# A change to a kernel

A Trainium2 kernel in Tile. Each change is traced through the code before it is run; then its result is given, and at the end why.

## The inputs

From the reference program:

~~~python
D_MODEL = 1024
BATCH = 1
SEQ = 512
DEPTH = 1
HEAD_DIM = 64
DILATED_GROUPS = ((128, 1), (512, 4), (2048, 16))
N_DIL = len(DILATED_GROUPS)
HEADS_PER_GROUP = 8
N_ATTN_HEADS = N_DIL * HEADS_PER_GROUP
ATTN_WIDTH = N_ATTN_HEADS * HEAD_DIM
ATTN_OUT_WIDTH = HEADS_PER_GROUP * HEAD_DIM
ATTN_BLOCK = 128
N_REL_BUCKETS = 32
REL_MAX_DISTANCE = 2048
D_INNER = 2 * D_MODEL
SSM_HEAD_DIM = 64
N_SSM_HEADS = D_INNER // SSM_HEAD_DIM
N_SSM_GROUPS = 4
HEADS_PER_SSM_GROUP = N_SSM_HEADS // N_SSM_GROUPS
D_STATE = 128
CONV_WIDTH = 4
SSD_CHUNK = 128
XBC_WIDTH = D_INNER + 2 * N_SSM_GROUPS * D_STATE
N_BRANCHES = 2
D_FF = -(-8 * D_MODEL // (3 * 256)) * 256
IN_PROJ_WIDTH = 3 * ATTN_WIDTH + D_INNER + XBC_WIDTH + N_SSM_HEADS + N_BRANCHES * D_MODEL
EPS = 1e-6
kernel_name = "hybrid_dilated_attn_ssd_gated_block"
_drawn_inputs = setup_inputs
def setup_inputs(seed: int = 0) -> dict:
    key = jax.random.key(seed)
    ks = jax.random.split(key, 20)
    f32 = jnp.float32
    nrm = lambda k, shape, scale: jax.random.normal(k, shape, f32) * scale
    dt0 = jnp.exp(jax.random.uniform(ks[5], (DEPTH, N_SSM_HEADS), f32, math.log(1e-3), math.log(1e-1)))
    return {
        "x": nrm(ks[0], (BATCH, SEQ, D_MODEL), 1.0),
        "norm1_w": 1.0 + nrm(ks[1], (DEPTH, D_MODEL), 0.02),
        "w_in": nrm(ks[2], (DEPTH, D_MODEL, IN_PROJ_WIDTH), D_MODEL ** -0.5),
        "conv_w": nrm(ks[3], (DEPTH, CONV_WIDTH, XBC_WIDTH), CONV_WIDTH ** -0.5),
        "conv_b": nrm(ks[4], (DEPTH, XBC_WIDTH), 0.02),
        "dt_bias": dt0 + jnp.log(-jnp.expm1(-dt0)),
        "a_log": jnp.log(jax.random.uniform(ks[6], (DEPTH, N_SSM_HEADS), f32, 1.0, 16.0)),
        "d_skip": 1.0 + nrm(ks[7], (DEPTH, N_SSM_HEADS), 0.1),
        "ssm_norm_w": 1.0 + nrm(ks[8], (DEPTH, D_INNER), 0.02),
        "w_attn_branch": nrm(ks[9], (DEPTH, ATTN_OUT_WIDTH, D_MODEL), ATTN_OUT_WIDTH ** -0.5),
        "w_ssm_branch": nrm(ks[10], (DEPTH, D_INNER, D_MODEL), D_INNER ** -0.5),
        "w_out": nrm(ks[11], (DEPTH, D_MODEL, D_MODEL), D_MODEL ** -0.5),
        "norm2_w": 1.0 + nrm(ks[12], (DEPTH, D_MODEL), 0.02),
        "w_ffn_in": nrm(ks[13], (DEPTH, D_MODEL, 2 * D_FF), D_MODEL ** -0.5),
        "w_ffn_out": nrm(ks[14], (DEPTH, D_FF, D_MODEL), D_FF ** -0.5),
        "rel_bias": nrm(ks[15], (N_REL_BUCKETS, N_ATTN_HEADS), 0.5),
        "final_norm_w": 1.0 + nrm(ks[16], (D_MODEL,), 0.02),
    }
def setup_inputs(seed=0):
    import zlib
    import numpy as np
    out = dict(_drawn_inputs(seed))
    spreads = {}
    factors = {'norm1_w': 3.174,
     'conv_b': 3.836,
     'ssm_norm_w': 5.367,
     'norm2_w': 4.333,
     'final_norm_w': 23.35,
     'd_skip': 41.698}
    for name, (base, spread) in spreads.items():
        noise = np.random.default_rng([zlib.crc32(name.encode()), seed]).standard_normal(out[name].shape)
        drawn = base * np.exp(spread * noise) if base else spread * noise
        out[name] = __import__('jax').numpy.asarray(drawn.astype(out[name].dtype))
    for name, factor in factors.items():
        out[name] = (out[name] * factor).astype(out[name].dtype)
    return out
~~~

## The kernel

This version passes the check below. Parts that the changes do not touch are left out, as marked.

~~~python
from contextlib import ExitStack
import numpy as np
import concourse.bass as bass
import concourse.tile as tile
from concourse import mybir
from concourse._compat import with_exitstack
F32 = mybir.dt.float32
F32R = mybir.dt.float32r
AF = mybir.ActivationFunctionType
ALU = mybir.AluOpType
P = 128
S = 512
D = 1024
KD = D // P
NCH = S // P
HEADS = 8
NSH = 32
NG = 4
DFF = 2816
NF = DFF // P
EPS = 1e-6
NEG = -1e30
WARM = 6
Q0, K0, Z0, X0, B0, C0, G0 = 0, 12, 24, 40, 56, 60, 64
LREL = (383, 255, 255)
OREL = (0, 383, 638)
NREL = 893
_c = 0
PRM = {}
# ... lines 30 to 32 left out
NPRM = _c
class Weights:
    def __init__(self, nc, pool, chunks, dma_ahead=2, split_ahead=1):
        self.nc, self.pool, self.chunks = nc, pool, chunks
        self.da, self.sa = dma_ahead, split_ahead
        self.i = self.loaded = self.split = 0
        self.raw, self.parts = {}, {}
    def pieces(self, i, kt):
        return [slice(k, k + 1) for k in range(kt)] if i == 0 else [slice(0, kt)]
    def load(self, ahead=None, between=None):
        while self.loaded < min(len(self.chunks), self.i + (self.da if ahead is None else ahead) + 1):
            i = self.loaded
            src = self.chunks[i]
            kt, n = src.shape[1:]
            t = self.pool.tile([P, KD * P], F32, tag="wraw", name=f"wraw{i}")[:, : kt * n]
            v = t.rearrange("p (k n) -> p k n", n=n)
            for ks in self.pieces(i, kt):
                self.nc.sync.dma_start(v[:, ks, :], src[:, ks, :])
                if between:
                    between.pop(0)()
            self.raw[i] = t
            self.loaded += 1
    def fill(self, ahead=None):
        self.load(ahead)
        while self.split < min(len(self.chunks), self.i + (self.sa if ahead is None else ahead) + 1):
            i = self.split
            kt, n = self.chunks[i].shape[1:]
            r = self.raw.pop(i)
            hi = self.pool.tile([P, KD * P], F32R, tag="whi", name=f"whi{i}")[:, : kt * n]
            lo = self.pool.tile([P, KD * P], F32R, tag="wlo", name=f"wlo{i}")[:, : kt * n]
            for ks in self.pieces(i, kt):
                cs = slice(ks.start * n, ks.stop * n)
                self.nc.scalar.activation(hi[:, cs], r[:, cs], AF.Copy)
                self.nc.vector.tensor_sub(lo[:, cs], r[:, cs], hi[:, cs])
            self.parts[i] = tuple(t.rearrange("p (k n) -> p k n", n=n) for t in (hi, lo)) + (kt,)
            self.split += 1
    def next(self):
        self.fill()
        p = self.parts.pop(self.i)
        self.i += 1
        return p
@with_exitstack
def trunk(ctx: ExitStack, tc: tile.TileContext, xT, w_in, w_v, w_dt, w_attn, w_ssm, w_out, w_fi, w_fo,
          prm_d, relb_d, ident_d, tri_d, sid_d, oneh_d, outT, dbg=None):
    nc = tc.nc
    ev, act, gp, pe = nc.vector, nc.scalar, nc.gpsimd, nc.tensor
    def dump(name, t):
        if dbg and name in dbg:
            nc.gpsimd.dma_start(dbg[name], t)
    def mm(out, lhsT, rhs, start=True, stop=True):
        pe.matmul(out, lhsT, rhs, start=start, stop=stop, skip_group_check=True)
    cst = ctx.enter_context(tc.tile_pool(name="cst", bufs=1))
    wp = ctx.enter_context(tc.tile_pool(name="wp", bufs=3))
    psp = ctx.enter_context(tc.tile_pool(name="psp", bufs=5, space=bass.MemoryType.PSUM))
    drm = ctx.enter_context(tc.tile_pool(name="drm", bufs=1, space=bass.MemoryType.DRAM))
    cnt = [0]
    def bank(tag="aux"):
        cnt[0] += 1
        return psp.tile([P, S], F32, tag=tag, name=f"{tag}{cnt[0]}", bufs=4)
    prm = cst.tile([P, NPRM], F32, name="prm")
    ident = cst.tile([P, P], F32, name="ident")
    tri = cst.tile([P, P], F32, name="tri")
    ones = cst.tile([P, P], F32, name="ones")
    mhalf = cst.tile([P, NCH], F32, name="mhalf")
    relb = cst.tile([33, 24], F32, name="relb")
    def par(name, i=0, w=1):
        a = PRM[name][0]
        return prm[:, a + i : a + i + w]
    wst = Weights(nc, wp, _chunk_plan(w_in, w_v, w_attn, w_ssm, w_out, w_fi, w_fo))
    late, quick, slow = [], [], []
    def advance(work):
        while work:
            try:
                next(work[0])
                return
            except StopIteration:
                work.pop(0)
    def hook(end):
        now = late[:]
        del late[:]
        for f in now:
            f()
        for work in list(quick):
            advance(work)
        if end:
            advance(slow)
    def drain():
        while late or any(quick) or slow:
            hook(True)
    def project(ps, rhs, first=True, last=True, at=None):
        h, l, kt = wst.next()
        for k in range(kt):
            xh, xl = rhs[k]
            mm(ps, h[:, k, :], xh, start=first and k == 0, stop=False)
            mm(ps, h[:, k, :], xl, start=False, stop=False)
            mm(ps, l[:, k, :], xh, start=False, stop=last and k == kt - 1)
            if at is not None:
                if k in at:
                    at[k]()
            elif k == 3 and kt == KD:
                hook(False)
        if at is None:
            hook(True)
        return ps
    def split(pool, src, tag, i, tags=None):
        hi = pool.tile([P, S], F32R, tag=f"{tag}h{i}", name=f"{tag}h{i}_{cnt[0]}")
        lo = pool.tile([P, S], F32R, tag=f"{tag}l{i}", name=f"{tag}l{i}_{cnt[0]}")
        act.activation(hi, src, AF.Copy)
        ev.tensor_sub(lo, src, hi)
        return hi, lo
    def square_sums(ps, sq, first, last):
        for tt in range(sq.shape[1] // P):
            mm(ps[:, tt * 64 : tt * 64 + 64], sq[:, tt * P : tt * P + P], ones[:, :64], start=first and tt == 0, stop=last)
    def inv_root(pool, ps, nt, n, eps, tag):
        cnt[0] += 1
        v = pool.tile([P, NCH], F32, tag=f"{tag}v", name=f"{tag}v{cnt[0]}")[:, :nt]
        ev.tensor_scalar(v, ps[:, 0 : nt * 64 : 64], 1.0 / n, eps, op0=ALU.mult, op1=ALU.add)
        r = pool.tile([P, NCH], F32, tag=f"{tag}r", name=f"{tag}r{cnt[0]}")[:, :nt]
        gp.tensor_tensor(r, v, mhalf[:, :nt], ALU.pow)
        return r
    def mean_pow(pool, parts, n, eps, tag):
        ps = bank()
        for i, sq in enumerate(parts):
            square_sums(ps, sq, i == 0, i == len(parts) - 1)
        return inv_root(pool, ps, parts[0].shape[1] // P, n, eps, tag)
    def spread(r):
        pb = bank()
        for tt in range(r.shape[1]):
            mm(pb[:, tt * P : tt * P + P], r[:, tt : tt + 1].to_broadcast([P, P]), ident, start=(tt == 0))
        return pb
    def perm(t):
        return t.rearrange("p (i r) -> p r i", r=4)
    def values(ps, g, c, rows, at=None):
        h, l, kt = wst.next()
        for tt in range(NCH):
            for k in range(kt):
                xh, xl = [perm(x)[:, tt, :] if g else x[:, tt * P : tt * P + P] for x in rows[c * kt + k]]
                mm(ps[tt], xh, h[:, k, :], start=(c == 0 and k == 0), stop=False)
                mm(ps[tt], xh, l[:, k, :], start=False, stop=False)
                mm(ps[tt], xl, h[:, k, :], start=False, stop=(c == 3 and k == kt - 1))
            if at is not None:
                if (c, tt) in at:
                    at[c, tt]()
            elif tt % 2:
                hook(tt == 3)
    hcw = cst.tile([P, 96], F32, name="hcw")
    hcb = cst.tile([P, 24], F32, name="hcb")
    dt, la, te, eE = [cst.tile([P, P], F32, name=n) for n in ("dt", "la", "te", "eE")]
    relw = [drm.tile([HEADS, P, LREL[g]], F32, name=f"relw{g}") for g in range(3)]
    la_d = drm.tile([NSH, S], F32, name="la_d")
    v_d = drm.tile([P, NCH, S], F32, name="v_d")
    xn_cm = tc.tile_pool(name="xn", bufs=1, reuse_waits="tile", side="right")
    xnp = xn_cm.__enter__()
    order = tc.manual_schedule(engines={mybir.EngineType.PE, mybir.EngineType.DVE, mybir.EngineType.Activation})
    order.__enter__()
    with tc.tile_pool(name="s0", bufs=1, reuse_waits="tile") as s0:
        xt = [s0.tile([P, S], F32, name=f"x{k}") for k in range(KD)]
        xu = [tuple(s0.tile([P, S], F32R, name=f"xu{n}{k}") for n in "hl") for k in range(KD)]
        v0 = s0.tile([P, NCH, S], F32, name="v0")
        rv = s0.tile([HEADS, NREL], F32, name="rv")
        laf = s0.tile([32, S], F32, name="laf")
        t128 = s0.tile([P, S], F32, name="t128")
        ssum = s0.tile([P, S], F32, name="ssum")
        col = s0.tile([P, 32], F32, name="col")
        v, ab, e, ri, ss, s2, h, dta = [s0.tile([P, P], F32, name=f"c{i}") for i in range(8)]
        wd = s0.tile([P, KD, 32], F32, name="wd")
        sid = s0.tile([P, 64], F32, name="sid")
        oneh = s0.tile([33, NREL], F32, name="oneh")
        rb1 = s0.tile([P, S], F32, name="rb1")
        def load_x(k):
            nc.sync.dma_start(xt[k], xT[k * P : (k + 1) * P, :])
        nc.scalar.dma_start(prm, prm_d)
        wst.load(0, [lambda: load_x(0), lambda: load_x(1)])
        for k in (2, 3):
            load_x(k)
        wst.load(1)
        for k in range(4, KD):
            load_x(k)
        nc.sync.dma_start(wd, w_dt)
        wst.load()
        for t, src in ((ident, ident_d), (sid, sid_d), (relb[:32, :], relb_d), (oneh, oneh_d), (tri, tri_d)):
            nc.gpsimd.dma_start(t, src)
        ev.memset(ones, 1.0)
        ev.memset(mhalf, -0.5)
        ev.memset(col, 0.0)
        ev.memset(col[:, 0:1], 1.0)
        ev.memset(relb[32:33, :], 1.0)
        act.activation(v[:, :NCH], mhalf, AF.Exp)
        pv = [bank("mm") for _ in range(NCH)]
        pq, pd = bank(), bank()
        for i in range(WARM):
            mm(pd[:, :P], ones, ones)
        wst.fill(0)
        sqs = []
        for k in range(KD):
            hi, lo = xu[k]
            act.activation(hi, xt[k], AF.Copy, scale=par("n1", k))
            ev.scalar_tensor_tensor(lo, xt[k], par("n1", k), hi.bitcast(F32), op0=ALU.mult, op1=ALU.subtract)
            q = s0.tile([P, S], F32, name=f"sq1_{k}")
            if k % 2:
                act.activation(q, xt[k], AF.Square)
            else:
                gp.tensor_mul(q, xt[k], xt[k])
            sqs.append(q)
            if k == 2:
                wst.fill(1)
        ev.tensor_scalar(hcw, par("cw", 0, 96), 0.5, None, op0=ALU.mult)
        ev.tensor_scalar(hcb, par("cb", 0, 24), 0.5, None, op0=ALU.mult)
        ev.tensor_mul(wd, wd, par("n1", 0, KD).unsqueeze(2).to_broadcast([P, KD, 32]))
        ch = lambda t: t.rearrange("p (c h) -> p c h", h=32)
        r1 = []
        def rel_rows(g):
            o, n = OREL[g], LREL[g]
            ps = bank()
            mm(ps[:HEADS, :n], relb[:, g * HEADS : (g + 1) * HEADS], oneh[:, o : o + n])
            act.activation(rv[:, o : o + n], ps[:HEADS, :n], AF.Copy)
            nc.sync.dma_start(relw[g], rv[:, o : o + n].unsqueeze(1).to_broadcast([HEADS, P, n]))
        def column_sums():
            for k in range(KD):
                r = slice(32 * (k % 4), 32 * (k % 4) + 32)
                mm(pq[r, :], col, sqs[k], start=(k < 4), stop=(k >= 4))
            act.activation(ssum, pq, AF.Copy)
        def steps():
            for k in range(KD):
                r = slice(32 * (k % 4), 32 * (k % 4) + 32)
                mm(pd[r, :], wd[:, k, :], xt[k], start=(k < 4), stop=(k >= 4))
            act.activation(t128, pd, AF.Copy)
        def first_root():
            ps = bank()
            square_sums(ps, ssum, True, True)
            r1.append(inv_root(s0, ps, NCH, D, EPS, "n1"))
        def steps_by_token():
            pt = bank()
            for c in range(NCH):
                mm(pt[:, c * 64 : c * 64 + 64], t128[:, c * P : c * P + P], sid, start=(c == 0))
            for c in range(NCH):
                ev.scalar_tensor_tensor(v[:, c * 32 : c * 32 + 32], pt[:, c * 64 : c * 64 + 32], r1[0][:, c : c + 1],
                                        par("dtb", 0, 32), op0=ALU.mult, op1=ALU.add)
        def softplus():
            ev.scalar_tensor_tensor(ab, v, -1.0, v, op0=ALU.mult, op1=ALU.max)
            act.activation(e, ab, AF.Exp, scale=-1.0)
            ev.tensor_scalar(v, v, 0.0, None, op0=ALU.max)
            ev.tensor_scalar(ri, e, 2.0, None, op0=ALU.add)
            ev.reciprocal(ri, ri)
            ev.tensor_mul(ss, e, ri)
            ev.tensor_mul(s2, ss, ss)
            ev.tensor_scalar(h, s2, 1.0 / 15, None, op0=ALU.mult)
            for c in (13, 11, 9, 7, 5, 3):
                ev.scalar_tensor_tensor(h, h, 1.0 / c, s2, op0=ALU.add, op1=ALU.mult)
            ev.scalar_tensor_tensor(h, h, 1.0, ss, op0=ALU.add, op1=ALU.mult)
            ev.scalar_tensor_tensor(dt, h, 2.0, v, op0=ALU.mult, op1=ALU.add)
            ax = s0.tile([P, 32], F32, name="ax")
            act.activation(ax, par("alog", 0, 32), AF.Exp)
            ev.scalar_tensor_tensor(ch(dta), ch(dt), -1.0, ax.unsqueeze(1).to_broadcast([P, NCH, 32]), op0=ALU.mult, op1=ALU.mult)
        xn = []
        xm, todo = {}, []
        def normalised(ks):
            for k in ks:
                xm[k] = s0.tile([P, S], F32, tag="xm", name=f"xm{k}", bufs=3)
                ev.scalar_tensor_tensor(xm[k], xt[k], par("n1", k), rb1, op0=ALU.mult, op1=ALU.mult)
                hi = xnp.tile([P, S], F32R, name=f"xnh{k}")
                lo = xnp.tile([P, S], F32R, name=f"xnl{k}")
                xn.append((hi, lo))
                act.activation(hi, xm[k], AF.Copy)
                todo.append(k)
                if len(todo) > 1 or k == KD - 1:
                    for _ in range(len(todo) if k == KD - 1 else 1):
                        i = todo.pop(0)
                        (gp if i % 2 else ev).tensor_sub(xn[i][1], xm[i], xn[i][0])
        def first_rows():
            act.activation(rb1, spread(r1[0]), AF.Copy)
        def keep(tt):
            act.activation(v0[:, tt, :], pv[tt], AF.Copy, scale=r1[0][:, tt : tt + 1])
        def decays():
            pl = bank()
            mm(pl[:, :P], tri, dta)
            mm(pl[:, P : 2 * P], ones, dta, start=False)
            act.activation(la, pl[:, :P], AF.Copy)
            act.activation(eE, pl[:, P : 2 * P], AF.Exp)
            ev.tensor_sub(te, pl[:, P : 2 * P], la)
            act.activation(te, te, AF.Exp)
        def decay_rows():
            pf = bank()
            for c in range(NCH):
                pe.transpose(pf[:32, c * P : c * P + P], la[:, c * 32 : c * 32 + 32], ident)
            act.activation(laf, pf[:32, :], AF.Copy)
            gp.dma_start(la_d, laf)
            dump("dt", dt)
            dump("la", laf)
        at = {(1, 3): column_sums, (2, 0): steps, (2, 1): first_root, (2, 3): steps_by_token, (3, 0): first_rows}
        at[3, 0] = lambda: (first_rows(), normalised(range(0, 2)), keep(0))
        at[3, 1] = lambda: (normalised(range(2, 4)), keep(1))
        at[3, 2] = lambda: (normalised(range(4, 6)), keep(2))
        at[3, 3] = lambda: (normalised(range(6, 8)), keep(3), nc.sync.dma_start(v_d, v0))
        for c in range(NCH):
            values(pv, 0, c, xu, at)
        softplus()
        pb0 = project(bank("mm"), xn, at={1: lambda: rel_rows(0), 3: lambda: rel_rows(1), 6: lambda: rel_rows(2)})
        pc0 = project(bank("mm"), xn, at={1: decays, 6: decay_rows})
    order.__exit__(None, None, None)
    sbr_cm = tc.tile_pool(name="sbr", bufs=1, reuse_waits="tile")
    sbrp = sbr_cm.__enter__()
    holder = {}
    sbr = [None] * KD
    ssm = [None] * 16
    def conv_silu(pool, ps, t, tag, bufs):
        acc = pool.tile([P, S], F32, tag="acc", name=f"acc{t}", bufs=2)
        w = lambda i: par("cw", t * 4 + i)
        act.activation(acc, ps, AF.Identity, bias=hcb[:, t : t + 1], scale=hcw[:, t * 4 + 3 : t * 4 + 4])
        for d in range(1, 4):
            ev.scalar_tensor_tensor(acc[:, d:], ps[:, : S - d], hcw[:, t * 4 + 3 - d : t * 4 + 4 - d], acc[:, d:],
                                    op0=ALU.mult, op1=ALU.add)
        th = pool.tile([P, S], F32, tag="th", name=f"th{t}", bufs=2)
        act.activation(th, acc, AF.Tanh)
        out = pool.tile([P, S], F32, tag=tag, name=f"{tag}_{t}", bufs=bufs)
        ev.scalar_tensor_tensor(out, th, 1.0, acc, op0=ALU.add, op1=ALU.mult)
        return out
    with tc.tile_pool(name="sp", bufs=1, reuse_waits="tile") as sp:
        yg = {}
        zs, xf, xm = {}, {}, {}
        def rows(t):
            lab = sp.tile([P, 2, S], F32, tag="lab", name=f"lab{t}", bufs=2)
            nc.sync.dma_start(lab, la_d[2 * t : 2 * t + 2, :].partition_broadcast(P))
            return lab
        def pair(t, g, Bt, Cf, cbm, lab):
            h0 = 2 * t
            x_tm = xm.pop(t)
            xw = sp.tile([P, 3, 2, 64], F32, tag="xw", name=f"xw{t}", bufs=2)
            de = te.rearrange("p (c h) -> p c h", h=32)[:, 0:3, h0 : h0 + 2]
            ev.tensor_mul(xw, x_tm[:, 0:3, :].rearrange("p c (e d) -> p c e d", e=2), de.unsqueeze(3).to_broadcast([P, 3, 2, 64]))
            a = sp.tile([P, 2, S], F32, tag="a", name=f"a{t}", bufs=2)
            for e in range(2):
# ... lines 365 to 368 left out
            act.activation(a, a, AF.Exp)
            ev.tensor_mul(a, a, cbm.rearrange("p c n -> p (c n)").unsqueeze(1).to_broadcast([P, 2, S]))
            ce = sp.tile([P, 2, S - P], F32, tag="ce", name=f"ce{t}", bufs=2)
            act.activation(ce, lab[:, :, P:], AF.Exp)
            gp.tensor_mul(ce, ce, Cf[:, P:].unsqueeze(1).to_broadcast([P, 2, S - P]))
            yield
            pst = bank()
            for c in range(3):
                mm(pst[:, c * P : c * P + P], Bt[:, c, :], xw[:, c].rearrange("p e d -> p (e d)"), start=(c == 0))
            Sx = sp.tile([P, 3, P], F32, tag="S", name=f"S{t}", bufs=2)
            act.activation(Sx[:, 0, :], pst[:, :P], AF.Copy)
            for c in (1, 2):
                for e in range(2):
                    i = c * 32 + h0 + e
                    ev.scalar_tensor_tensor(Sx[:, c, e * 64 : e * 64 + 64], Sx[:, c - 1, e * 64 : e * 64 + 64], eE[:, i : i + 1],
                                            pst[:, c * P + e * 64 : c * P + e * 64 + 64], op0=ALU.mult, op1=ALU.add)
            yield
            py = bank()
            for e in range(2):
# ... lines 388 to 393 left out
            y = sp.tile([P, S], F32, tag="yg", name=f"yg{t}", bufs=5)
            ev.scalar_tensor_tensor(y, xf.pop(t), par("dsk", t), py, op0=ALU.mult, op1=ALU.add)
            dump(f"y{t}", y)
            gp.tensor_mul(y, y, zs.pop(t))
            yg[t] = y
            if t % 4 == 0:
                yg[g, "s"] = sp.tile([P, S], F32, tag="sqs", name=f"sqs{g}", bufs=1)
                act.activation(yg[g, "s"], y, AF.Square)
            else:
                sq = sp.tile([P, S], F32, tag="sq", name=f"sq{t}", bufs=1)
                act.activation(sq, y, AF.Square)
                gp.tensor_add(yg[g, "s"], yg[g, "s"], sq)
            yield
            if t % 4 == 3:
                quick[1].append(group_end(g))
        def group_end(g):
            r = mean_pow(sp, [yg.pop((g, "s"))], 512, 4.0 * EPS, "gn")
            yield
            pb = spread(r)
            rb = sp.tile([P, S], F32, tag="gnb", name=f"gnb{g}")
            act.activation(rb, pb, AF.Copy)
            yield
            for t in range(4 * g, 4 * g + 4):
                y = yg.pop(t)
                ev.scalar_tensor_tensor(y, y, par("nsw", t), rb, op0=ALU.mult, op1=ALU.mult)
                dump(f"ssm{t}", y)
                cnt[0] += 1
                ssm[t] = split(holder["ssm"], y, "ssm", t % 8)
                if t % 2:
                    yield
        def ssm_half(j, half):
            ps = project(bank("mm"), [ssm[8 * half + i] for i in range(8)])
            if half == 0:
                sbr[j] = sbrp.tile([P, S], F32, name=f"sbr{j}")
                act.activation(sbr[j], ps, AF.Copy)
            else:
                ev.tensor_add(sbr[j], sbr[j], ps)
        def transposed(src, tag, bufs, name, t=None):
            out = sp.tile([P, NCH, P], F32, tag=tag, name=name, bufs=bufs)
            def go():
                pt = bank()
                for c in range(NCH):
                    pe.transpose(pt[:, c * P : c * P + P], src[:, c * P : c * P + P], ident)
                if t is None:
                    act.activation(out, pt.rearrange("p (c n) -> p c n", c=NCH), AF.Copy)
                else:
                    for c in range(NCH):
                        for e in range(2):
                            i = c * 32 + 2 * t + e
                            act.activation(out[:, c, e * 64 : e * 64 + 64], pt[:, c * P + e * 64 : c * P + e * 64 + 64],
                                           AF.Copy, scale=dt[:, i : i + 1])
            late.append(go)
            return out
        ssm_cm = tc.tile_pool(name="ssm", bufs=1, reuse_waits="tile", side="right")
        holder["ssm"] = ssm_cm.__enter__()
        quick += [[], []]
        for g in range(NG):
            ps = project(bank("mm"), xn) if g else pb0
            Bf = conv_silu(sp, ps, 16 + g, "Bf", 1)
            Bt = transposed(Bf, "Bt", 2, f"Bt{g}")
            ps = project(bank("mm"), xn) if g else pc0
            Cf = conv_silu(sp, ps, 20 + g, "Cf", 2)
            cbm = sp.tile([P, NCH, P], F32, tag="cbm", name=f"cbm{g}", bufs=2)
            def scores(Bf=Bf, Cf=Cf, cbm=cbm):
                pc = bank()
                for c in range(NCH):
                    mm(pc[:, c * P : c * P + P], Bf[:, c * P : c * P + P], Cf[:, c * P : c * P + P], start=(c == 0))
                ev.tensor_mul(cbm, pc.rearrange("p (c n) -> p c n", c=NCH), tri.unsqueeze(1).to_broadcast([P, NCH, P]))
            late.append(scores)
            for p in range(4):
                t = 4 * g + p
                ps = project(bank("mm"), xn)
                xf[t] = conv_silu(sp, ps, t, "xf", 3)
                dump(f"xf{t}", xf[t])
                xm[t] = transposed(xf[t], "xm", 3, f"xtm{t}", t)
                lab = rows(t)
                ps = project(bank("mm"), xn)
                th = sp.tile([P, S], F32, tag="th", name=f"thz{t}", bufs=2)
                act.activation(th, ps, AF.Tanh, scale=0.5)
                zs[t] = sp.tile([P, S], F32, tag="zs", name=f"zs{t}", bufs=3)
                ev.scalar_tensor_tensor(zs[t], th, 1.0, ps, op0=ALU.add, op1=ALU.mult)
                quick[0].append(pair(t, g, Bt, Cf, cbm, lab))
            if g == 2:
                for j in range(KD):
                    ssm_half(j, 0)
        pv = [bank("mm") for _ in range(NCH)]
        for c in range(4):
            values(pv, 1, c, xn)
    attn = [None] * 4
    mscr = [drm.tile([S, 2], F32, name=f"mscr{i}") for i in range(4)]
    nscr = [drm.tile([S, 2], F32, name=f"nscr{i}") for i in range(4)]
    dscr = [drm.tile([S, 2], F32, name=f"dscr{i}") for i in range(4)]
    ahl_cm = tc.tile_pool(name="ahl", bufs=1, reuse_waits="tile", side="right")
    with tc.tile_pool(name="ap", bufs=1, reuse_waits="tile") as ap:
        def tl(shape, tag, name, bufs):
            return ap.tile(shape, F32, tag=tag, name=name, bufs=bufs)
        def regular(t):
            return t.rearrange("p (r i) -> p r i", r=4)
        def softmax_pair(hp, q, k):
            nat = lambda d: d.rearrange("(b p) e -> p b e", p=P)
            stp = lambda d: d.rearrange("(i r) e -> i r e", r=4)
            Ls = []
            m0 = tl([P, NCH, 2], "m0", f"m0_{hp}", 2)
            m1 = tl([P, NCH, 2], "m1", f"m1_{hp}", 2)
            for e in range(2):
# ... lines 499 to 501 left out
                T1 = tl([P, 256], "T1", f"T1_{h}", 2)
                skew = lambda g: relw[g][h].rearrange("a b -> (a b)")[127 : 127 + P * (LREL[g] - 1)].rearrange(
                    "(q w) -> q w", w=LREL[g] - 1)
                nc.sync.dma_start(T0, skew(0)[:, :256])
                nc.sync.dma_start(T1[:, :P], skew(1)[:, :P])
                nc.sync.dma_start(T1[:, P:], skew(2)[:, :P])
                L0 = tl([P, 896], "L0", f"L0_{h}", 2)
                L1 = tl([P, 1024], "L1", f"L1_{h}", 2)
# ... lines 510 to 556 left out
            PT = []
            for e in range(2):
                L0, L1 = Ls[e]
                P0 = tl([P, 896], "P0", f"P0_{hp}_{e}", 2)
                P1 = tl([P, 1024], "P1", f"P1_{hp}_{e}", 2)
                for src, dst, n in ((L0, P0, 7), (L1, P1, 8)):
                    for s in range(0, n, 4):
                        m = min(4, n - s)
                        pt = bank()
                        for i in range(m):
                            pe.transpose(pt[:, i * P : i * P + P], src[:, (s + i) * P : (s + i + 1) * P], ident)
                        if s == 0:
                            act.activation(dst[:, : m * P], pt[:, : m * P], AF.Copy)
                        else:
                            ev.tensor_copy(dst[:, s * P : (s + m) * P], pt[:, : m * P])
                PT.append((P0, P1))
                yield
            o0, o1 = bank(), bank()
            for e in range(2):
# ... lines 576 to 578 left out
                for j in range(4):
                    w = 256 if j < 3 else P
                    mm(o0[er, j * P : j * P + w], vt[0][:, j, hc], P0[:, j * 256 : j * 256 + w], start=(j == 0))
                for r in range(4):
                    for g in (1, 2):
                        mm(o1[er, r * P : r * P + P], vt[g][:, r, hc], P1[:, (2 * r + g - 1) * P : (2 * r + g) * P],
                           start=(r == 0 and g == 1))
            rd = tl([P, NCH, 2], "rd", f"rd_{hp}", 2)
# ... lines 587 to 589 left out
            for e in range(2):
                for b in range(4):
                    mm(pr[e * 64 : e * 64 + 64, b * P : b * P + P], rd[:, b, e : e + 1].to_broadcast([P, 64]), ident, start=(b == 0))
            t = tl([P, S], "ot", f"ot{hp}", 2)
            act.activation(perm(t), regular(o1), AF.Copy)
            ev.tensor_add(t, t, o0)
            ev.tensor_mul(t, t, pr)
            dump(f"attn{hp}", t)
            if hp == 0:
                holder["ahl"] = ahl_cm.__enter__()
            attn[hp] = split(holder["ahl"], t, "at", hp)
            yield
        def ttr(out, ps, T, m):
            ev.tensor_tensor_reduce(out, ps, T, 1.0, -3.0e38, op0=ALU.add, op1=ALU.max, accum_out=m)
        vt = [tl([P, NCH, S], f"vt{g}", f"vt{g}", 1) for g in range(3)]
        def keep_values(g):
            for tt in range(NCH):
                act.activation(vt[g][:, tt, :], pv[tt], AF.Copy)
        keep_values(1)
        pv = [bank("mm") for _ in range(NCH)]
        for c in range(4):
            values(pv, 2, c, xn)
        keep_values(2)
        nc.sync.dma_start(vt[0], v_d)
        drain()
        del quick[:]
        for j in range(KD):
            ssm_half(j, 1)
            dump(f"sbr{j}", sbr[j])
        ssm_cm.__exit__(None, None, None)
        for hp in range(4):
            q, k = [], []
            for g in range(3):
                ps = project(bank("mm"), xn)
                t = tl([P, S], f"q{g}", f"q{g}_{hp}", 2)
                if g == 0:
                    act.activation(t, ps, AF.Copy, scale=0.125)
                else:
                    act.activation(regular(t), perm(ps), AF.Copy, scale=0.125)
                q.append(t)
                ps = project(bank("mm"), xn)
                t = tl([P, S], f"k{g}", f"k{g}_{hp}", 2)
                if g == 0:
                    act.activation(t, ps, AF.Copy)
                else:
                    ev.tensor_copy(regular(t), perm(ps))
                k.append(t)
            slow.append(softmax_pair(hp, q, k))
        for j in range(KD):
            ps = project(bank("mm"), xn)
            t = tl([P, S], "ot", f"g1_{j}", 2)
            act.activation(t, ps, AF.Tanh, scale=0.5)
            ev.scalar_tensor_tensor(sbr[j], t, 1.0, sbr[j], op0=ALU.add, op1=ALU.mult)
        drain()
    mg_cm = tc.tile_pool(name="mg", bufs=1, reuse_waits="tile")
    mgp = mg_cm.__enter__()
    merged = []
    for j in range(KD):
        pg = project(bank("mm"), xn)
        th = mgp.tile([P, S], F32, tag="th", name=f"g0_{j}", bufs=2)
        act.activation(th, pg, AF.Tanh, scale=0.5)
        pa = project(bank("mm"), attn)
        ev.scalar_tensor_tensor(th, th, 1.0, pa, op0=ALU.add, op1=ALU.mult)
        ev.tensor_add(th, th, sbr[j])
        dump(f"mg{j}", th)
        merged.append(split(mgp, th, "mg", j))
    ahl_cm.__exit__(None, None, None)
    xn_cm.__exit__(None, None, None)
    hp_ = ctx.enter_context(tc.tile_pool(name="h1", bufs=1, reuse_waits="tile", side="right"))
    h1, h1w = [], []
    h1a = hp_.tile([P, KD, S], F32, name="h1a")
    ssq = None
    for j in range(KD):
        t = h1a[:, j, :]
        nc.scalar.dma_start(t, xT[j * P : (j + 1) * P, :])
        ps = project(bank("mm"), merged)
        ev.scalar_tensor_tensor(t, ps, 0.5, t, op0=ALU.mult, op1=ALU.add)
        dump(f"h1_{j}", t)
        h1.append(t)
        hi = hp_.tile([P, S], F32R, name=f"h1h{j}")
        lo = hp_.tile([P, S], F32R, name=f"h1l{j}")
        act.activation(hi, t, AF.Copy, scale=par("n2", j))
        ev.scalar_tensor_tensor(lo, t, par("n2", j), hi.bitcast(F32), op0=ALU.mult, op1=ALU.subtract)
        h1w.append((hi, lo))
        sq = hp_.tile([P, S], F32, tag="sq", name=f"sq2_{j}", bufs=2)
        act.activation(sq, t, AF.Square)
        if j == 0:
            ssq = hp_.tile([P, S], F32, tag="ssq", name="ssq2")
# ... lines 678 to 682 left out
    fp = ctx.enter_context(tc.tile_pool(name="ffn", bufs=1, reuse_waits="tile"))
    rb2 = fp.tile([P, S], F32, name="rb2")
    def second_norm():
        r = mean_pow(fp, [ssq], D, EPS, "n2")
        late.append(lambda: act.activation(rb2, spread(r), AF.Copy))
# ... lines 688 to 690 left out
    for j in range(NF):
        pg, pu = pend
        gs = fp.tile([P, S], F32, tag="gs", name=f"gs{j}", bufs=2)
        ev.tensor_mul(gs, pg, rb2)
        th = fp.tile([P, S], F32, tag="fth", name=f"fth{j}", bufs=2)
        act.activation(th, gs, AF.Tanh, scale=0.5)
        us = fp.tile([P, S], F32, tag="us", name=f"us{j}", bufs=2)
# ... lines 698 to 704 left out
    for j in range(KD - 1):
        ps = bank("mm")
# ... lines 707 to 709 left out
        ev.scalar_tensor_tensor(t, ps, 0.5, t, op0=ALU.mult, op1=ALU.add)
        sq = hp_.tile([P, S], F32, tag="sq", name=f"sq3_{j}", bufs=2)
        act.activation(sq, t, AF.Square)
        if j == 0:
            ssq = hp_.tile([P, S], F32, tag="ssq", name="ssq3")
# ... lines 715 to 717 left out
        act.activation(t, t, AF.Copy, scale=par("nf", j))
    j = KD - 1
    t = h1[j]
    HS = S // 2
    parts = [wst.next() for _ in range(0, NF, 8)]
    for hf in range(2):
        cs = slice(hf * HS, hf * HS + HS)
        ps = bank("mm")[:, :HS]
# ... lines 726 to 734 left out
        sq = fp.tile([P, HS], F32, tag="sq4", name=f"sq4_{hf}", bufs=2)
# ... lines 736 to 738 left out
        rb = fp.tile([P, HS], F32, tag="rb3", name=f"rb3_{hf}", bufs=2)
# ... lines 740 to 770 left out
def _buckets(dist):
    big = 16 + (np.log(np.maximum(dist, 1).astype(np.float32) / 16) / np.log(128.0).astype(np.float32) * 16).astype(np.int32)
    return np.where(dist < 16, dist, np.minimum(big, 31))
def _constants():
    ident = np.eye(P, dtype=np.float32)
    tri = np.triu(np.ones((P, P), np.float32))
    oneh = np.zeros((33, NREL), np.float32)
# ... lines 778 to 791 left out
def _blocks(w):
    k, n = w.shape
    return np.ascontiguousarray(w.reshape(k // P, P, n // P, P).transpose(2, 1, 0, 3))
def _pack(i):
# ... lines 796 to 798 left out
    def put(name, v):
        lo, hi = PRM[name]
        prm[:, lo:hi] = v
# ... lines 802 to 811 left out
    ident, tri, oneh = _constants()
    a, b, c = 2 * 12 * P, 3 * 12 * P, 36 * P + 2048 + 3072
    return dict(
# ... lines 815 to 824 left out
        relb=np.ascontiguousarray(f(i["rel_bias"])),
        ident=ident,
        tri=tri,
        sid=np.tile(np.eye(32, dtype=np.float32), (4, 2)),
        oneh=oneh,
    )
def kernel(**inputs):
    import concourse.bacc as _bacc
    from concourse.bass_utils import run_bass_kernel_spmd as _run
    nc = _bacc.Bacc("TRN2", target_bir_lowering=False, num_devices=1)
    arrays = _pack(inputs)
    args = [nc.dram_tensor(n, a.shape, F32, kind="ExternalInput").ap() for n, a in arrays.items()]
    out = nc.dram_tensor("outT", (D, S), F32, kind="ExternalOutput").ap()
    with tile.TileContext(nc, schedule_with_timeline_sim=True) as tc:
        trunk(tc, *args, out)
    r = _run(nc, [arrays], core_ids=[0])
    return np.ascontiguousarray(r.results[0]["outT"].T)[None]
~~~

## The check

Each version is built for the chip and then run in the instruction-level simulator with its race detector on. The run must end, and the outputs must be finite and agree with the reference within bounds. A version can fail by a data race, a semaphore race, a deadlock, NaN or inf, wrong values, a read of memory that it has not written, or a refusal by the build. The simulator fills memory that was never written with NaN and refuses most reads of bytes that still belong to an earlier tile. Tile gives a tile its slot at its first write; tiles of one tag take their slots in the order in which the code first writes them, while other ready work may be reordered; a deadlock over slots is found when the kernel is built. The race detector takes semaphore waits and drains, with what follows from them, as order. Queue order serves between TensorE's matmuls and transposes, except in the row-tile case below; on another engine it does not order a compute instruction's write after an earlier compute instruction's read, whatever the distance. It also counts as data races, when nothing orders them, two engines on one PSUM bank and 32-partition quadrant, reads included; two matmuls from different row tiles of one tiling mode into one bank and quadrant; and two Pool instructions in which different Q7 cores both read or both write the same 16 partitions, the cores being counted from each operand's start partition. A wait on an engine's compute instruction covers its earlier compute instructions. Most reads of SBUF or PSUM bytes last written under another tensor's name are refused, padding included.

## Change 1, to the kernel above

~~~diff
--- before.py
+++ after.py
@@ -52,7 +52,7 @@
                     between.pop(0)()
             self.raw[i] = t
             self.loaded += 1
-    def fill(self, ahead=None):
+    def fill(self, ahead=None, between=None):
         self.load(ahead)
         while self.split < min(len(self.chunks), self.i + (self.sa if ahead is None else ahead) + 1):
             i = self.split
@@ -64,6 +64,8 @@
                 cs = slice(ks.start * n, ks.stop * n)
                 self.nc.scalar.activation(hi[:, cs], r[:, cs], AF.Copy)
                 self.nc.vector.tensor_sub(lo[:, cs], r[:, cs], hi[:, cs])
+                if between:
+                    between.pop(0)()
             self.parts[i] = tuple(t.rearrange("p (k n) -> p k n", n=n) for t in (hi, lo)) + (kt,)
             self.split += 1
     def next(self):
@@ -160,9 +162,19 @@
         for tt in range(r.shape[1]):
             mm(pb[:, tt * P : tt * P + P], r[:, tt : tt + 1].to_broadcast([P, P]), ident, start=(tt == 0))
         return pb
+    def rel_rows(pool, g):
+        o, n = OREL[g], LREL[g]
+        oneh, rv = [pool.tile([P, S], F32, tag=f"sbr{2 * g + i}", name=f"rel{i}_{g}") for i in range(2)]
+        nc.gpsimd.dma_start(oneh[:33, :n], oneh_d[:, o : o + n])
+        def go():
+            ps = bank()
+            mm(ps[:HEADS, :n], relb[:, g * HEADS : (g + 1) * HEADS], oneh[:33, :n])
+            act.activation(rv[:HEADS, :n], ps[:HEADS, :n], AF.Copy)
+            nc.gpsimd.dma_start(relw[g], rv[:HEADS, :n].unsqueeze(1).to_broadcast([HEADS, P, n]))
+        return go
     def perm(t):
         return t.rearrange("p (i r) -> p r i", r=4)
-    def values(ps, g, c, rows, at=None):
+    def values(ps, g, c, rows, keep, at=None):
         h, l, kt = wst.next()
         for tt in range(NCH):
             for k in range(kt):
@@ -170,6 +182,8 @@
                 mm(ps[tt], xh, h[:, k, :], start=(c == 0 and k == 0), stop=False)
                 mm(ps[tt], xh, l[:, k, :], start=False, stop=False)
                 mm(ps[tt], xl, h[:, k, :], start=False, stop=(c == 3 and k == kt - 1))
+            if c == 3:
+                keep(tt)
             if at is not None:
                 if (c, tt) in at:
                     at[c, tt]()
@@ -180,7 +194,7 @@
     dt, la, te, eE = [cst.tile([P, P], F32, name=n) for n in ("dt", "la", "te", "eE")]
     relw = [drm.tile([HEADS, P, LREL[g]], F32, name=f"relw{g}") for g in range(3)]
     la_d = drm.tile([NSH, S], F32, name="la_d")
-    v_d = drm.tile([P, NCH, S], F32, name="v_d")
+    v_d = [drm.tile([P, NCH, S], F32, name=f"v_d{g}") for g in range(2)]
     xn_cm = tc.tile_pool(name="xn", bufs=1, reuse_waits="tile", side="right")
     xnp = xn_cm.__enter__()
     order = tc.manual_schedule(engines={mybir.EngineType.PE, mybir.EngineType.DVE, mybir.EngineType.Activation})
@@ -189,7 +203,6 @@
         xt = [s0.tile([P, S], F32, name=f"x{k}") for k in range(KD)]
         xu = [tuple(s0.tile([P, S], F32R, name=f"xu{n}{k}") for n in "hl") for k in range(KD)]
         v0 = s0.tile([P, NCH, S], F32, name="v0")
-        rv = s0.tile([HEADS, NREL], F32, name="rv")
         laf = s0.tile([32, S], F32, name="laf")
         t128 = s0.tile([P, S], F32, name="t128")
         ssum = s0.tile([P, S], F32, name="ssum")
@@ -197,7 +210,6 @@
         v, ab, e, ri, ss, s2, h, dta = [s0.tile([P, P], F32, name=f"c{i}") for i in range(8)]
         wd = s0.tile([P, KD, 32], F32, name="wd")
         sid = s0.tile([P, 64], F32, name="sid")
-        oneh = s0.tile([33, NREL], F32, name="oneh")
         rb1 = s0.tile([P, S], F32, name="rb1")
         def load_x(k):
             nc.sync.dma_start(xt[k], xT[k * P : (k + 1) * P, :])
@@ -210,8 +222,8 @@
             load_x(k)
         nc.sync.dma_start(wd, w_dt)
         wst.load()
-        for t, src in ((ident, ident_d), (sid, sid_d), (relb[:32, :], relb_d), (oneh, oneh_d), (tri, tri_d)):
-            nc.gpsimd.dma_start(t, src)
+        for t, src in ((ident, ident_d), (sid, sid_d), (tri, tri_d)):
+            nc.sync.dma_start(t, src)
         ev.memset(ones, 1.0)
         ev.memset(mhalf, -0.5)
         ev.memset(col, 0.0)
@@ -222,9 +234,8 @@
         pq, pd = bank(), bank()
         for i in range(WARM):
             mm(pd[:, :P], ones, ones)
-        wst.fill(0)
         sqs = []
-        for k in range(KD):
+        def split_x(k):
             hi, lo = xu[k]
             act.activation(hi, xt[k], AF.Copy, scale=par("n1", k))
             ev.scalar_tensor_tensor(lo, xt[k], par("n1", k), hi.bitcast(F32), op0=ALU.mult, op1=ALU.subtract)
@@ -234,19 +245,17 @@
             else:
                 gp.tensor_mul(q, xt[k], xt[k])
             sqs.append(q)
-            if k == 2:
-                wst.fill(1)
+        wst.fill(0, [lambda: split_x(0), lambda: split_x(1)])
+        split_x(2)
+        split_x(3)
+        wst.fill(1)
+        for k in range(4, KD):
+            split_x(k)
         ev.tensor_scalar(hcw, par("cw", 0, 96), 0.5, None, op0=ALU.mult)
         ev.tensor_scalar(hcb, par("cb", 0, 24), 0.5, None, op0=ALU.mult)
         ev.tensor_mul(wd, wd, par("n1", 0, KD).unsqueeze(2).to_broadcast([P, KD, 32]))
         ch = lambda t: t.rearrange("p (c h) -> p c h", h=32)
         r1 = []
-        def rel_rows(g):
-            o, n = OREL[g], LREL[g]
-            ps = bank()
-            mm(ps[:HEADS, :n], relb[:, g * HEADS : (g + 1) * HEADS], oneh[:, o : o + n])
-            act.activation(rv[:, o : o + n], ps[:HEADS, :n], AF.Copy)
-            nc.sync.dma_start(relw[g], rv[:, o : o + n].unsqueeze(1).to_broadcast([HEADS, P, n]))
         def column_sums():
             for k in range(KD):
                 r = slice(32 * (k % 4), 32 * (k % 4) + 32)
@@ -271,14 +280,18 @@
         def softplus():
             ev.scalar_tensor_tensor(ab, v, -1.0, v, op0=ALU.mult, op1=ALU.max)
             act.activation(e, ab, AF.Exp, scale=-1.0)
+            yield
             ev.tensor_scalar(v, v, 0.0, None, op0=ALU.max)
             ev.tensor_scalar(ri, e, 2.0, None, op0=ALU.add)
             ev.reciprocal(ri, ri)
             ev.tensor_mul(ss, e, ri)
+            yield
             ev.tensor_mul(s2, ss, ss)
             ev.tensor_scalar(h, s2, 1.0 / 15, None, op0=ALU.mult)
             for c in (13, 11, 9, 7, 5, 3):
                 ev.scalar_tensor_tensor(h, h, 1.0 / c, s2, op0=ALU.add, op1=ALU.mult)
+                if c == 9:
+                    yield
             ev.scalar_tensor_tensor(h, h, 1.0, ss, op0=ALU.add, op1=ALU.mult)
             ev.scalar_tensor_tensor(dt, h, 2.0, v, op0=ALU.mult, op1=ALU.add)
             ax = s0.tile([P, 32], F32, name="ax")
@@ -320,15 +333,15 @@
             dump("dt", dt)
             dump("la", laf)
         at = {(1, 3): column_sums, (2, 0): steps, (2, 1): first_root, (2, 3): steps_by_token, (3, 0): first_rows}
-        at[3, 0] = lambda: (first_rows(), normalised(range(0, 2)), keep(0))
-        at[3, 1] = lambda: (normalised(range(2, 4)), keep(1))
-        at[3, 2] = lambda: (normalised(range(4, 6)), keep(2))
-        at[3, 3] = lambda: (normalised(range(6, 8)), keep(3), nc.sync.dma_start(v_d, v0))
+        at[3, 0] = lambda: (first_rows(), normalised(range(0, 2)))
+        at[3, 1] = lambda: normalised(range(2, 4))
+        at[3, 2] = lambda: normalised(range(4, 6))
+        at[3, 3] = lambda: (normalised(range(6, 8)), nc.sync.dma_start(v_d[0], v0))
         for c in range(NCH):
-            values(pv, 0, c, xu, at)
-        softplus()
-        pb0 = project(bank("mm"), xn, at={1: lambda: rel_rows(0), 3: lambda: rel_rows(1), 6: lambda: rel_rows(2)})
-        pc0 = project(bank("mm"), xn, at={1: decays, 6: decay_rows})
+            values(pv, 0, c, xu, keep, at)
+        chain = softplus()
+        pb0 = project(bank("mm"), xn, at={k: lambda: next(chain, None) for k in (0, 2, 4, 6)})
+        pc0 = project(bank("mm"), xn, at={2: decays, 6: decay_rows})
     order.__exit__(None, None, None)
     sbr_cm = tc.tile_pool(name="sbr", bufs=1, reuse_waits="tile")
     sbrp = sbr_cm.__enter__()
@@ -424,7 +437,7 @@
         def ssm_half(j, half):
             ps = project(bank("mm"), [ssm[8 * half + i] for i in range(8)])
             if half == 0:
-                sbr[j] = sbrp.tile([P, S], F32, name=f"sbr{j}")
+                sbr[j] = sbrp.tile([P, S], F32, tag=f"sbr{j}", name=f"sbr{j}")
                 act.activation(sbr[j], ps, AF.Copy)
             else:
                 ev.tensor_add(sbr[j], sbr[j], ps)
@@ -460,6 +473,8 @@
                     mm(pc[:, c * P : c * P + P], Bf[:, c * P : c * P + P], Cf[:, c * P : c * P + P], start=(c == 0))
                 ev.tensor_mul(cbm, pc.rearrange("p (c n) -> p c n", c=NCH), tri.unsqueeze(1).to_broadcast([P, NCH, P]))
             late.append(scores)
+            if g == 1:
+                late.extend([rel_rows(sbrp, i) for i in range(3)])
             for p in range(4):
                 t = 4 * g + p
                 ps = project(bank("mm"), xn)
@@ -477,8 +492,17 @@
                 for j in range(KD):
                     ssm_half(j, 0)
         pv = [bank("mm") for _ in range(NCH)]
+        vs = {}
+        def stage(tt):
+            if tt % 2 == 0:
+                vs[0] = sp.tile([P, 2, S], F32, tag="a", name=f"vs{tt}", bufs=2)
+            act.activation(vs[0][:, tt % 2, :], pv[tt], AF.Copy)
+            if tt % 2:
+                nc.sync.dma_start(v_d[1][:, tt - 1 : tt + 1, :], vs[0])
         for c in range(4):
-            values(pv, 1, c, xn)
+            values(pv, 1, c, xn, stage)
+        drain()
+        del quick[:]
     attn = [None] * 4
     mscr = [drm.tile([S, 2], F32, name=f"mscr{i}") for i in range(4)]
     nscr = [drm.tile([S, 2], F32, name=f"nscr{i}") for i in range(4)]
@@ -602,17 +626,11 @@
         def ttr(out, ps, T, m):
             ev.tensor_tensor_reduce(out, ps, T, 1.0, -3.0e38, op0=ALU.add, op1=ALU.max, accum_out=m)
         vt = [tl([P, NCH, S], f"vt{g}", f"vt{g}", 1) for g in range(3)]
-        def keep_values(g):
-            for tt in range(NCH):
-                act.activation(vt[g][:, tt, :], pv[tt], AF.Copy)
-        keep_values(1)
+        for g in range(2):
+            nc.sync.dma_start(vt[g], v_d[g])
         pv = [bank("mm") for _ in range(NCH)]
         for c in range(4):
-            values(pv, 2, c, xn)
-        keep_values(2)
-        nc.sync.dma_start(vt[0], v_d)
-        drain()
-        del quick[:]
+            values(pv, 2, c, xn, lambda tt: act.activation(vt[2][:, tt, :], pv[tt], AF.Copy))
         for j in range(KD):
             ssm_half(j, 1)
             dump(f"sbr{j}", sbr[j])
~~~

### Trace

1. The hunks, in order.
 - `fill` gains `between`, popped once per split piece. It touches tags `whi` and `wlo`.
 - A new `rel_rows(pool, g)` uses tags `sbr{2*g+i}`, reads `relb` and writes `relw[g]`. `values` gains `keep`, called at c == 3.
 - `v_d` becomes a list of two DRAM tiles.
 - `rv` and `oneh` leave pool `s0`.
 - The small-constant load loop shrinks from five entries to three and moves to `nc.sync`.
 - `wst.fill(0)` and the x loop are interleaved through `split_x`.
 - The old `rel_rows` is removed. `softplus` becomes a generator with three yields.
 - The `at` table drops its `keep` calls. `pb0` steps the chain; `pc0` runs `decays` at k = 2.
 - `sbr[j]` gets tag `sbr{j}`. The three `rel_rows` closures join `late` at g == 1.
 - `stage` writes group 1 values through tag `a` into `v_d[1]`, and `drain()` moves inside `sp`.
 - `vt[0]` and `vt[1]` come from DRAM; `vt[2]` is filled through `keep`.

2. `fill`'s `between`. `wst.fill(0, [lambda: split_x(0), lambda: split_x(1)])` splits chunk 0 only, since `self.i` is 0 and ahead is 0. Does every lambda run? `values` reads `rows[c * kt + k]` for c in 0..3 over 8 rows, so kt is 2. `pieces(0, 2)` gives two slices, so two pops. Then `split_x(2)`, `split_x(3)`, `fill(1)` and k = 4..7 follow. `sqs` is appended in order 0..7 and `xu[0..7]` are all written before `values`. Nothing is lost.

3. `keep` in `values`. At c = 3, tt = 0, `keep(0)` scales `pv[0]` by `r1[0][:, 0:1]`. Is `r1` filled by then? `first_root` ran at (2, 1) and appended it, so yes. The copy follows the matmul with `stop=(c == 3 and k == kt - 1)` on the same bank, and Tile orders the pair. At tt = 3, `keep(3)` precedes the `at[3, 3]` entry, so `v0` is complete before `nc.sync.dma_start(v_d[0], v0)`.

4. The `softplus` chain. Three yields make four segments; the calls at k = 0, 2, 4, 6 run four `next(chain, None)`. The first call ends after `e`, the second after `ss`, the third after c == 9 and the fourth runs to the end, writing `dt` and `dta`. `decays` comes at k = 2 of the following project, after `dta`. In program order each consumer follows its producer, and the chain's tiles share no slot, so the chain closes no cycle in the manual order.

5. Constant loads. The old tuple held `(ident, ident_d), (sid, sid_d), (relb[:32, :], relb_d), (oneh, oneh_d), (tri, tri_d)`. The new one holds `(ident, ident_d), (sid, sid_d), (tri, tri_d)`. Two loads are gone. `oneh` is replaced by `nc.gpsimd.dma_start(oneh[:33, :n], oneh_d[:, o : o + n])` in the new `rel_rows`. Who now writes `relb[:32, :]`? The diff adds no other DMA from `relb_d`. The remaining write to `relb` is `ev.memset(relb[32:33, :], 1.0)`, which covers one partition, 32. The parts left out are ones that the change does not touch, and the code before it had its load of these rows in the loop just cut.

6. The consumer of `relb`. At g = 1 of the SSD loop, `late.extend([rel_rows(sbrp, i) for i in range(3)])` queues three closures. The next `project`, for t = 4, calls `hook(False)` at k = 3 and runs `late`: `scores`, then `go` for 0, 1, 2. `go` does `mm(ps[:HEADS, :n], relb[:, g * HEADS : (g + 1) * HEADS], oneh[:33, :n])`. With g = 0 the stationary operand is `relb[0:33, 0:8]`, of which partitions 0..31 have no writer. The tile does have a slot, because the memset wrote row 32, so the absence of a first write does not block the schedule. The matmul then reads 32 × 8 words that nothing wrote. The simulator holds NaN there. A zero in `oneh` does not mask it, as NaN times zero is NaN. This is a certain read of unwritten memory, on every schedule.

7. What would follow. `act.activation(rv[:HEADS, :n], ps[:HEADS, :n], AF.Copy)` and the DMA would put NaN in `relw[0]`, and `softmax_pair` loads it through `skew(0)` into `T0`. The NaN is a consequence; the unwritten read at the matmul comes first.

8. Slots of the `sbr` tags. Tags `sbr0`..`sbr5` hold `rel0_0`..`rel1_2`, each [128, 512] like `sbr[j]`. Are they free before `ssm_half(0, 0)` at g == 2? The closures ran in the first project of g == 1's pair loop, and the code writes the `sbr` tiles later. All accesses to the `rel` tiles, the DMA into `relw[g]` included, come before those writes in the code and need nothing behind them, so no slot cycle. `oneh[:33, :n]` and `rv[:HEADS, :n]` are written over the extents read; n is at most 383 of 512.

9. `stage` and tag `a`. tt = 0 takes `vs0`, tt = 1 fills its second half and starts the DMA of planes 0:2; tt = 2 and 3 do the same with `vs2` for planes 2:4. The shape equals `a`'s [P, 2, S], with two slots. Can a half-filled `vs0` wait on a pair's `a`? Each pair's step writes only its own `a`, and its readers do not depend on `vs`, so the slot frees. All four planes of `v_d[1]` are written before `vt[1]` is read.

10. The moved `drain()`. Pairs and group ends use aux banks, not `mm`; `slow` is empty there. `ssm[8..15]` are made before `ssm_half(j, 1)`. The `pv` banks of tag `mm` are read by `stage` before group 2's banks are first written. This closes.

11. New operands. The DMAs on `nc.gpsimd` and `nc.sync` touch SBUF and DRAM only; the PSUM reads in `keep` and `stage` are on ScalarE, which the PSUM page of the Trainium skill allows. No GpSimd instruction gains a PSUM operand.

12. Weighing. The reshuffled queues, tags and drains close. The one certain fault is the dropped load of `relb[:32, :]`: the first relative-bias matmul in g == 1 reads 32 partitions that no instruction wrote. NaN in the bias tables would only follow from it. The forecast is a refused read of unwritten memory, with NaN as the nearest alternative label.

Verdict before the run: it reads memory that it has not written, or goes out of bounds (chance of passing: 3 in 100).

### Result

The version read memory that it had not written, or went out of bounds.

~~~text
RuntimeError: Attempt to read data for sbuf tensor relb_71 (id: 11) accessed memory that's partially uninitialized
~~~

## Trying a fix

Steps 5 and 6 found this fault. The message's `relb_71` is the tile `relb`: rows 0 to 31 lost their load from `relb_d`, and only row 32 has its memset, hence "partially uninitialized". The load returns as a fourth entry of the changed loop, on `nc.sync`.

~~~diff
--- before.py
+++ after.py
@@ -223,5 +223,5 @@
         nc.sync.dma_start(wd, w_dt)
         wst.load()
-        for t, src in ((ident, ident_d), (sid, sid_d), (tri, tri_d)):
+        for t, src in ((ident, ident_d), (sid, sid_d), (tri, tri_d), (relb[:32, :], relb_d)):
             nc.sync.dma_start(t, src)
         ev.memset(ones, 1.0)
~~~

The DMA writes rows 0 to 31 and the memset writes row 32, so all 33 rows read by the three `rel_rows` matmuls have a writer traced before them. `relb` already has its place in `cst`, so no space is added. The remaining risk is a fault that this read hid, in the `sbr` tags, the `vs` tiles or the moved `drain()`. Their orders close when recounted, so a pass is likely. Chance of passing: 88 in 100.

The patched version passed the check.

The run confirms that rows 0 to 31 of `relb` were what the check refused, and that no further fault in the `sbr` tags, the `vs` tiles or the moved `drain()` stops this check; the patched version was not run on a chip. The patch cures the fault and gives up no part of the change. The load could also stand beside the `oneh` load, ahead of the first `go`, but no run tested that place.

## Why change 1 failed

The deciding rule is in the stated check: a version can fail by a read of memory that it has not written. A write to one row of a tile gives it a slot but does not fill the other rows. Before the change, the entry `(relb[:32, :], relb_d)` in the five-entry loop protected these lines. A chip would be harmed too (not run): without that entry the code never brings the bias table into SBUF, so the matmul would use whatever lay there.

The trace in hindsight. The forecast was right, and steps 5 and 6 decided it: the first by asking who writes `relb[:32, :]`, the second by following the reader to `relb[0:33, 0:8]`. Both hold.

Step 2 infers kt = 2 from the eight rows, with `_chunk_plan` left out; step 7 leans on `softmax_pair`, partly left out. The patched version passed with the same `sbr` tags, tag `a` staging and earlier `drain()`, so the conclusions of steps 8 to 10 are supported in the simulator. Its pass settles nothing about the chip.

To carry over. When a change drops or moves a load, find every later read of the rows that it wrote and name a writer that is ordered before each read; a load whose rows nothing reads any more may go. A memset of one row gives the tile a slot but does not fill the others.
